# A change to a kernel

A Trainium2 kernel in Tile for eight cores. Each change is traced through the code before it is run; then its result is given, and at the end why.

## The inputs

From the reference program:

~~~python
D_MODEL = 2048
BATCH = 1
SEQ = 512
DEPTH = 1
GRID_W = 64
ROPE_THETA = 10000.0
Q_BLOCK = 128
RMS_EPS = 1e-6
MLA_HEADS = 8
MLA_Q_RANK = 512
MLA_KV_RANK = 256
MLA_NOPE_DIM = 128
MLA_ROPE_DIM = 64
MLA_V_DIM = 128
GQA_HEADS = 8
GQA_KV_HEADS = 2
GQA_HEAD_DIM = 128
GQA_GROUP = GQA_HEADS // GQA_KV_HEADS
N_EXPERTS = 16
EC_CAPACITY = 2
EXPERT_FF = 1024
IN_WIDTHS = (
    MLA_Q_RANK,
    MLA_KV_RANK,
    MLA_ROPE_DIM,
    GQA_HEADS * GQA_HEAD_DIM,
    GQA_KV_HEADS * GQA_HEAD_DIM,
    GQA_KV_HEADS * GQA_HEAD_DIM,
    D_MODEL,
    D_MODEL,
)
IN_COLS = sum(IN_WIDTHS)
IN_SPLITS = tuple(int(s) for s in np.cumsum(IN_WIDTHS)[:-1])
kernel_name = "hybrid_mla_gqa_axial_ec_moe_encoder"
_drawn_inputs = setup_float32
def setup_float32(seed: int = 0) -> dict:
    key = jax.random.key(0)
    ks = jax.random.split(key, 24)
    f32 = jnp.float32
    L = DEPTH
    def w(k, shape, fan_in):
        return jax.random.normal(k, shape, f32) * (fan_in ** -0.5)
    def gain(k, shape):
        return 1.0 + 0.02 * jax.random.normal(k, shape, f32)
    return {
        "x": jax.random.normal(ks[0], (BATCH, SEQ, D_MODEL), f32),
        "c": jax.random.normal(ks[1], (BATCH, D_MODEL), f32),
        "w_ada": w(ks[2], (L, D_MODEL, 6 * D_MODEL), D_MODEL),
        "b_ada": 0.02 * jax.random.normal(ks[3], (L, 6 * D_MODEL), f32),
        "g_mix": gain(ks[4], (L, D_MODEL)),
        "w_in": w(ks[5], (L, D_MODEL, IN_COLS), D_MODEL),
        "g_cq": gain(ks[6], (L, MLA_Q_RANK)),
        "g_ckv": gain(ks[7], (L, MLA_KV_RANK)),
        "w_uq": w(ks[8], (L, MLA_Q_RANK, MLA_HEADS * (MLA_NOPE_DIM + MLA_ROPE_DIM)), MLA_Q_RANK),
        "w_ukv": w(ks[9], (L, MLA_KV_RANK, MLA_HEADS * (MLA_NOPE_DIM + MLA_V_DIM)), MLA_KV_RANK),
        "g_qn": gain(ks[10], (L, GQA_HEAD_DIM)),
        "g_kn": gain(ks[11], (L, GQA_HEAD_DIM)),
        "w_br_a": w(ks[12], (L, MLA_HEADS * MLA_V_DIM, D_MODEL), MLA_HEADS * MLA_V_DIM),
        "w_br_b": w(ks[13], (L, GQA_HEADS * GQA_HEAD_DIM, D_MODEL), GQA_HEADS * GQA_HEAD_DIM),
        "w_out": w(ks[14], (L, D_MODEL, D_MODEL), D_MODEL),
        "g_ffn": gain(ks[15], (L, D_MODEL)),
        "w_router": w(ks[16], (L, D_MODEL, N_EXPERTS), D_MODEL),
        "w_e_gate": w(ks[17], (L, N_EXPERTS, D_MODEL, EXPERT_FF), D_MODEL),
        "w_e_up": w(ks[18], (L, N_EXPERTS, D_MODEL, EXPERT_FF), D_MODEL),
        "w_e_down": w(ks[19], (L, N_EXPERTS, EXPERT_FF, D_MODEL), EXPERT_FF),
        "g_final": gain(ks[20], (D_MODEL,)),
    }
def setup_float32(seed=0):
    import zlib
    import numpy as np
    out = dict(_drawn_inputs(seed))
    spreads = {}
    factors = {'g_mix': 6.085,
     'g_cq': 8.0,
     'g_ckv': 8.0,
     'g_qn': 8.0,
     'g_kn': 7.905,
     'g_ffn': 2.917,
     'g_final': 2.875}
    for name, (base, spread) in spreads.items():
        noise = np.random.default_rng([zlib.crc32(name.encode()), seed]).standard_normal(out[name].shape)
        drawn = base * np.exp(spread * noise) if base else spread * noise
        out[name] = __import__('jax').numpy.asarray(drawn.astype(out[name].dtype))
    for name, factor in factors.items():
        out[name] = (out[name] * factor).astype(out[name].dtype)
    return out
def setup_inputs():
    return {k: jnp.asarray(v).astype(jnp.bfloat16) for k, v in setup_float32(0).items()}
~~~

## The kernel

This version passes the check below. Parts that the changes do not touch are left out, as marked.

~~~python
import numpy as np
import concourse.bass as bass
from concourse import mybir
BF = mybir.dt.bfloat16
F16 = mybir.dt.float16
F32 = mybir.dt.float32
AF = mybir.ActivationFunctionType
OP = mybir.AluOpType
AX = mybir.AxisListType
EIGHT = ("core_a", "core_b", "hbm")
GROUPS = [list(range(8))]
EPS = 1e-6
def input_shard_spec():
    return {
        "g_cq": (None, EIGHT),
        "g_ckv": (None, EIGHT),
        "w_e_gate": (None, EIGHT, None, None),
        "w_e_up": (None, EIGHT, None, None),
        "w_e_down": (None, EIGHT, None, None),
    }
def _tables():
    t = np.arange(512)
    f = (10000.0 ** (-np.arange(32, dtype=np.float32) / 32)).astype(np.float32)
    def ang(pos):
        return pos.astype(np.float32)[:, None] * f[None, :]
    a1, ar, ac = ang(t), ang(t // 64), ang(t % 64)
    tab = np.stack(
        [np.cos(ar), np.cos(ac), np.sin(ar), np.sin(ac), np.cos(a1), np.sin(a1)], 1
    )
    return np.ascontiguousarray(
        tab.reshape(4, 128, 192).transpose(1, 0, 2).astype(np.float32)
    )
def _consts():
    i = np.arange(128)
    pair = np.zeros((128, 128), np.float32)
    pair[i, i] = 1
    pair[i, (i + 64) % 128] = 1
    tri = (i[None, :] < i[:, None]).astype(np.float32)
    iota = np.tile(np.arange(64, dtype=np.float32)[None], (128, 1))
    ind = np.zeros((128, 2), np.float32)
    ind[0:64, 0] = 1
    ind[64:96, 1] = 1
    return np.concatenate([pair, tri, iota, ind], 1)
def kernel(tc, ins, outs):
    nc = tc.nc
    out = outs[0][0]
    pid = nc.sync.partition_id()
    vpid = nc.vector.partition_id()
    tabs_d = nc.inline_tensor(_tables(), name="rope_tabs")
    idn_d = nc.inline_tensor(np.eye(128, dtype=np.float32), name="idn_tab")
    cst_d = nc.inline_tensor(_consts(), name="cst_tab")
    from contextlib import ExitStack
    es = ExitStack()
    with es:
# ... lines 55 to 57 left out
        def ps(dtype=F32, tag="ps"):
            return pp.tile(
                [128, 512 if dtype == F32 else 1024], dtype, tag=tag, bufs=6 if tag == "ps" else 2, name=tag
            )
        uid = [0]
        def wt(shape, dtype, tag=None, bufs=1):
            uid[0] += 1
            nm = f"{tag or 't'}_{uid[0]}"
            return cpool.tile(shape, dtype, tag=tag or nm, bufs=bufs, name=nm)
        def at(kb, shape, dtype):
            uid[0] += 1
            nm = f"ar{kb}_{uid[0]}".replace(".", "p")
            return arena.tile(shape, dtype, tag=nm, bufs=1, name=nm, offset=int(kb * 1024))
        def act(o, i, func=AF.Copy, **kw):
            return nc.scalar.activation(o, i, func, **kw)
        def vts(o, i, s1, op0, s2=None, op1=None, eng=None, **kw):
            e = eng or nc.vector
            if op1 is None:
                return e.tensor_scalar(o, i, s1, None, op0, **kw)
            return e.tensor_scalar(o, i, s1, s2, op0, op1, **kw)
        def vtt(o, a, b, op, eng=None):
            return (eng or nc.vector).tensor_tensor(o, a, b, op)
        def vstt(o, a, s, b, op0, op1, **kw):
            return nc.vector.scalar_tensor_tensor(o, a, s, b, op0, op1, **kw)
        mm = nc.tensor.matmul
        tr = nc.tensor.transpose
        chain = []
        SYNC = mybir.DependencyInfo(
            mybir.DependencyClass.Sync, mybir.DependencyReason.DATA
        )
        def wload(o, i, k=3, free=False):
            d = nc.sync.dma_start(out=o, in_=i)
            if free:
                return d
            if k and len(chain) >= k:
                tc.add_manual_dep(d.ins, chain[-k].ins.name, SYNC, reason="throttle")
            chain.append(d)
            return d
        def group(dsts):
            return tc.collective(replica_groups=GROUPS, shared_outs=[d[:] for d in dsts], sems=len(dsts))
        def send(cc, j, pairs, **kw):
            inc = 0
            for d, s in pairs:
                inc += cc.remote_dma_broadcast_einops(d, s, remote_sem=cc.sems[j], **kw)
            cc.wait_inc(cc.sems[j], inc, acquire=[d for d, _ in pairs])
        AG = dict(repeat="R p f -> S p R f")
        def rstd_pow(o, ss, scale):
            vts(o, ss, scale, OP.mult, EPS, OP.add)
            nc.gpsimd.tensor_tensor(o, o, mhalf[:, 0 : o.shape[1]], OP.pow)
        idn = wt([128, 128], F32)
        mhalf = wt([128, 16], F32)
        nc.gpsimd.memset(mhalf[:], -0.5)
        xbf = at(0, [128, 4, 2048], BF)
        xr = ins["x"][0].rearrange("(t p) c -> t p c", p=128)
        rows = wt([128, 128], BF)
        for a, b, nm in ((0, 16, "c"), (16, 112, "b_ada"), (112, 128, "g_mix")):
            wload(rows[a:b], ins[nm][0].rearrange("(t p) -> t p", p=128), free=True)
        nc.scalar.dma_start(out=idn[:], in_=idn_d[:, :])
        for t in range(4):
            wload(xbf[:, t], xr[t], k=0)
        wada1 = at(16, [128, 16, 2, 256], BF)
        wadar = ins["w_ada"][0].rearrange("(t p) c -> p t c", p=128)
        for kk in range(2):
            for j in range(2):
                wload(
                    wada1[:, kk * 8 : kk * 8 + 8, j],
                    wadar[:, kk * 8 : kk * 8 + 8, bass.ds(pid * 256 + j * 2048, 256)],
                    k=0,
                )
        wz = at(160, [128, 16, 264], BF)
        wv = at(168.25, [128, 16, 128], BF)
        winr = ins["w_in"][0].rearrange("(t p) c -> p t c", p=128)
        kvh = pid // 4
        for kk in range(2):
            s = slice(kk * 8, kk * 8 + 8)
            wload(wz[:, s, 96:224], winr[:, s, bass.ds(pid * 128 + 832, 128)], k=2)
            wload(wz[:, s, 0:64], winr[:, s, bass.ds(pid * 64, 64)], k=2)
            wload(wz[:, s, 64:96], winr[:, s, bass.ds(pid * 32 + 512, 32)], k=2)
            wload(wz[:, s, 224:232], winr[:, s, bass.ds(pid * 8 + 768, 8)], k=2)
            wload(wz[:, s, 232:264], winr[:, s, bass.ds(pid * 32 + 1856, 32)], k=2)
        tabs = at(176, [128, 4, 6, 32], F32)
        wload(tabs[:].rearrange("p t a f -> p t (a f)"), tabs_d[:, :, :], k=2)
        gqk = wt([128, 2, 128], BF)
        wload(gqk[:, 0], ins["g_qn"].broadcast_to([128, 128]), free=True)
        wload(gqk[:, 1], ins["g_kn"].broadcast_to([128, 128]), free=True)
        gA = wt([96, 1], BF)
        wload(gA[0:64], ins["g_cq"].rearrange("a b -> b a"), free=True)
        wload(gA[64:96], ins["g_ckv"].rearrange("a b -> b a"), free=True)
        cst = wt([128, 322], F32)
        wload(cst[:], cst_d[:, :], free=True)
        pairt, tri, iota, ind = cst[:, 0:128], cst[:, 128:256], cst[:, 256:320], cst[0:96, 320:322]
        wload(wv[:], winr[:, :, bass.ds(kvh * 128 + 2112, 128)], k=2)
        wuq = at(172.5, [128, 4, 192], BF)
        wukv = at(174, [128, 2, 256], BF)
        for s in range(4):
            wload(
                wuq[:, s],
                ins["w_uq"][0].rearrange("(R s p) c -> s R p c", R=8, s=4)[s][
                    :, :, bass.ds(pid * 192, 192)
                ],
                k=2,
            )
        for s in range(2):
            wload(
                wukv[:, s],
                ins["w_ukv"][0].rearrange("(R s p) c -> s R p c", R=8, s=2)[s][
                    :, :, bass.ds(pid * 256, 256)
                ],
                k=2,
            )
        wada2 = at(32, [128, 4, 16, 256], BF)
        for j in range(4):
            for kk in range(2):
                s = slice(kk * 8, kk * 8 + 8)
                wload(wada2[:, j, s], wadar[:, s, bass.ds(pid * 256 + (2 + j) * 2048, 256)])
        wg = at(64, [128, 16, 512], BF)
        for j in range(2):
            for kk in range(2):
                s = slice(kk * 8, kk * 8 + 8)
                wload(
                    wg[:, s, j * 256 : (j + 1) * 256],
                    winr[:, s, bass.ds(pid * 256 + 2368 + j * 2048, 256)],
                )
        wrt = wt([128, 16, 16], BF)
# ... lines 182 to 211 left out
        wzero = wt([128, 512], BF)
        nc.gpsimd.memset(wzero[:], 0.0)
        pw = ps(tag="pg")
        for _ in range(16):
# ... lines 216 to 224 left out
        scf = wt([128, 16], F32)
        vstt(scf[:], th[:], 1.0, cols[:, 0:16], OP.add, OP.mult)
        vts(scf[:], scf[:], 0.5, OP.mult)
        sc2 = wt([128, 16, 2], F16)
        nc.vector.tensor_copy(sc2[:, :, 0], scf[:])
        vtt(sc2[:, :, 1], scf[:], sc2[:, :, 0], OP.subtract)
        b3 = cols[:].rearrange("p (s t) -> p s t", t=16)
        idh = wt([128, 128], F16)
        nc.vector.tensor_copy(idh[:], idn[:])
        rstdx = wt([128, 4], F32)
        jk = at(112, [128, 2048], BF)
        xnT = at(128, [128, 16, 512], F32)
        for t in range(4):
            r = rstdx[:, t : t + 1]
            act(jk[:], xbf[:, t], AF.Square, accum_out=r)
            rstd_pow(r, r, 1.0 / 2048)
            dgh = wt([128, 128], BF, tag="dgh", bufs=2)
            dgl = wt([128, 128], BF, tag="dgl", bufs=2)
            vts(dgh[:], idn[:], r, OP.mult)
            vstt(dgl[:], idn[:], r, dgh[:], OP.mult, OP.subtract)
            for g in range(4):
                p = ps()
                for j in range(4):
                    k = g * 4 + j
                    for i, d in enumerate((dgh, dgl)):
                        mm(
                            p[:, j * 128 : (j + 1) * 128],
                            lhsT=xbf[:, t, k * 128 : (k + 1) * 128],
                            rhs=d[:],
                            start=i == 0,
# ... lines 255 to 263 left out
        def modcols(w, o, tag="ps"):
            p = ps(tag=tag)
            for ct in range(2):
                for k in range(16):
                    mm(
                        p[:, ct * 2 : ct * 2 + 2],
                        lhsT=w(k, ct),
                        rhs=sc2[:, k],
                        start=k == 0,
                        stop=k == 15,
                    )
            nc.vector.tensor_reduce(o, p[:, 0:4].rearrange("p (c h) -> p c h", h=2), AX.X, OP.add)
        mall = wt([128, 8, 4], F32)
        with group([mall]) as cc:
            for j in range(2):
                modcols(lambda k, ct: wada1[:, k, j, ct * 128 : (ct + 1) * 128], mown[:, j * 2 : j * 2 + 2])
            send(cc, 0, [(mall[:], mown[:])], **AG)
        shc = wt([128, 16], F32)
        ac = wt([128, 16], F32)
        mv = mall[:].rearrange("p r (j c) -> p j r c", j=2)
        vtt(shc[:].rearrange("p (r c) -> p r c", c=2), mv[:, 0], b3[:, 1].rearrange("p (r c) -> p r c", c=2), OP.add)
        vtt(ac[:].rearrange("p (r c) -> p r c", c=2), mv[:, 1], b3[:, 2].rearrange("p (r c) -> p r c", c=2), OP.add)
        vstt(ac[:], ac[:], 1.0, b3[:, 7], OP.add, OP.mult)
        gneg = at(175, [128, 2, 128], F32)
        vts(gneg[:], gqk[:], -1.0, OP.mult, eng=nc.gpsimd)
        T1 = [at(182 + 2 * j, [128, 4, 128], F32) for j in range(2)]
        T2 = [at(186 + 2 * j, [128, 4, 128], F32) for j in range(2)]
        for j in range(2):
            for h in range(2):
                v = lambda a: a.rearrange("p t (a h f) -> p t a h f", a=2, h=2)[:, :, :, h]
                g = lambda a, hh: a[:, j].rearrange("p (a h f) -> p a h f", a=2, h=2)[:, :, hh].unsqueeze(1).broadcast_to([128, 4, 2, 32])
                vtt(v(T1[j][:]), tabs[:, :, 0:2], g(gqk, h), OP.mult, eng=nc.gpsimd)
# ... lines 296 to 301 left out
        lat = es_lat.enter_context(group([cqT, ckvT, ssall, kall]))
# ... lines 303 to 333 left out
        for t in range(4):
            (act if t % 2 else nc.vector.tensor_copy)(qk[0][:, t], zp[t][:, 0:128])
        pss = ps()
        for t in range(4):
            mm(pss[:, t * 2 : t * 2 + 2], lhsT=sq[:, t * 128 : (t + 1) * 128], rhs=ind, start=True, stop=True)
        ssm = wt([128, 8], F32)
        nc.vector.tensor_copy(ssm[:], pss[:, 0:8])
        am = amine[:].rearrange("p a b -> p (a b)")
        send(lat, 0, [(cqT[:], am[0:64])], repeat="R (s p) f -> S (R p) s f", sizes=dict(s=4, p=16))
        send(lat, 1, [(ckvT[:], am[64:96])], repeat="R (s p) f -> S (R p) s f", sizes=dict(s=2, p=16))
        send(lat, 2, [(ssall[:], ssm[:])], **AG)
        send(lat, 3, [(kall[:], kko[:].rearrange("p a b -> p (a b)"))], **AG)
        es_lat.close()
        GU = []
        def gu_load(e, hf):
            for nm in ("w_e_gate", "w_e_up"):
                r = ins[nm][0, e].rearrange("(t p) c -> p t c", p=128)
                w = at(16 * len(GU), [128, 16, 512], BF)
                for i in range(4):
                    wload(w[:, i * 4 : i * 4 + 4], r[:, i * 4 : i * 4 + 4, hf * 512 : (hf + 1) * 512])
                GU.append(w)
        DN = []
        DSLOT = [160, 168, 128, 136, 0, 8, 16, 24]
        def dn_load(c):
            for e in range(2):
                r = ins["w_e_down"][0, e].rearrange("(t p) (h j c) -> p t h j c", p=128, h=2, j=4)
                w = at(DSLOT[len(DN)], [128, 8, 2, 256], BF)
                for h in range(2):
                    wload(w[:, :, h], r[:, :, h, c])
                DN.append(w)
        vh = at(153, [128, 4, 128], F16)
        va = at(154, [128, 4, 128], F16)
        sg = at(149, [128, 4, 512], F16)
        def gate(m):
            p = ps(tag="pg")
            for k in range(16):
                mm(p[:], lhsT=wg[:, k, m * 128 : (m + 1) * 128], rhs=hhi[:, k], start=k == 0, stop=k == 15)
                if k % 4 == 3 and k < 15:
                    yield
            act(sg[:, m], p[:], AF.Tanh, scale=0.5)
            yield
        def vproj():
            p = ps(tag="pg")
# ... lines 377 to 389 left out
        def modrest():
            for j in range(4):
                modcols(lambda k, ct: wada2[:, j, k, ct * 128 : (ct + 1) * 128], mc[:, j], tag="pg")
                yield
        def chain_of(*gens):
            for g in gens:
                yield from g
        filler = chain_of(vproj(), modrest(), gate(0), gate(1), gate(2), gate(3))
        def fill(n):
            for _ in range(n):
                if next(filler, 0) is None:
                    continue
        fill(4)
        def halves(z, h):
            return z.rearrange("p (x h f) -> p x h f", h=2, f=32)[:, :, h]
        def rope_big(j, rows_scale=None):
            rt2 = at(190, [128, 512], F32)
            tmq = at(192, [128, 512], F32)
            z = qk[j][:].rearrange("p t f -> p (t f)")
            t2 = T2[j][:].rearrange("p t f -> p (t f)")
            for h in range(2):
                vtt(halves(rt2[:], h), halves(z, 1 - h), halves(t2, h), OP.mult, eng=nc.gpsimd)
            vtt(tmq[:], z, T1[j][:].rearrange("p t f -> p (t f)"), OP.mult)
            vtt(z, tmq[:], rt2[:], OP.add)
        def sumsq(j, o):
            jq = at(192, [128, 4, 128], F32)
            act(jq[:].rearrange("p t f -> p (t f)"), qk[j][:].rearrange("p t f -> p (t f)"), AF.Square)
            nc.vector.tensor_reduce(o, jq[:], AX.X, OP.add)
        SPL = dict(qh=112, kh=114, qnh=116, knh=118, qrh=120, krh=122)
        def split(src, n, name):
            d = at(SPL[name], [n, 2, 512], F16)
            act(d[:, 0], src[0:n, :])
            vtt(d[:, 1], src[0:n, :], d[:, 0], OP.subtract)
            return d
# ... lines 424 to 540 left out
        att = es_att.enter_context(group([oaall, oball]))
        def scores(hd, t):
            pairs, scale = heads[hd][0:2]
            S = ps()
# ... lines 545 to 563 left out
        def ptrans(hd, t, pe, dg):
            pt = ps()
            for k in range(4):
                mm(pt[:, k * 128 : (k + 1) * 128], lhsT=pe[:, k * 128 : (k + 1) * 128], rhs=dg[:], start=True, stop=True)
            dst = PTs[hd][:, :, t * 128 : (t + 1) * 128]
            s = pt[:].rearrange("p (k q) -> p k q", k=4)
            if t % 2:
                act(dst, s)
            else:
                nc.vector.tensor_copy(dst, s)
        def finish_head(hd):
            _, _, v, oT, oall = heads[hd]
            o = ps()
            for k in range(4):
                mm(o[:], lhsT=v[:, k], rhs=PTs[hd][:, k], start=k == 0, stop=k == 3)
            act(oT[:], o[:])
            send(att, hd, [(oall[:], oT[:])], **AG)
        units = [(hd, t) for hd in range(2) for t in range(4)]
        prev = None
        for u in units:
            cur = (u, scores(*u))
# ... lines 585 to 587 left out
                if prev[0] == (0, 3):
                    finish_head(0)
            prev = cur
        fill(2)
        ptrans(*prev[0], *prev[1])
        finish_head(1)
        es_att.close()
        fill(100)
        gu_load(1, 0)
        for j, s in enumerate((3, 4, 5, 6)):
            vtt(mc[:, j], mc[:, j], b3[:, s, bass.ds(vpid * 2, 2)], OP.add)
        m24 = wt([128, 2, 2], F32)
        nc.vector.tensor_copy(m24[:, 0], mc[:, 1])
        nc.vector.tensor_copy(m24[:, 1], mc[:, 3])
        m24a = wt([128, 8, 4], F32)
        es_m = ExitStack()
        mall2 = [at(112 + 8 * m, [128, 8, 512], F16) for m in range(2)]
        mrg = es_m.enter_context(group([m24a, *mall2]))
        send(mrg, 0, [(m24a[:], m24[:].rearrange("p a b -> p (a b)"))], **AG)
        rv2 = wt([128, 2, 2], F32)
        vts(rv2[:, 0], mc[:, 0], 0.5, OP.mult)
        vstt(rv2[:, 1], mc[:, 2], 1.0, gffn_own[:], OP.add, OP.mult)
        prow = ps(tag="pg")
        for j in range(2):
            for ct in range(2):
                mm(prow[:, j * 256 + ct * 128 : j * 256 + (ct + 1) * 128], lhsT=rv2[:, j, ct : ct + 1].broadcast_to([128, 128]), rhs=idn[:], start=True, stop=True)
        mrow = at(182, [128, 2, 256], F32)
        nc.vector.tensor_copy(mrow[:].rearrange("p a b -> p (a b)"), prow[:])
        sh2 = wt([128, 16], F32)
        gt2c = wt([128, 16], F32)
        nc.vector.tensor_copy(sh2[:].rearrange("p (r c) -> p r c", c=2), m24a[:, :, 0:2])
        nc.vector.tensor_copy(gt2c[:].rearrange("p (r c) -> p r c", c=2), m24a[:, :, 2:4])
        wrf = at(184, [128, 16, 16], F32)
        nc.gpsimd.tensor_copy(wrf[:], wrt[:])
        wrf_own = wt([128, 2, 16], F32)
        nc.gpsimd.tensor_copy(wrf_own[:], wrt_own[:])
        xown = at(186, [128, 4, 256], BF)
        wload(xown[:], ins["x"][0][:, bass.ds(pid * 256, 256)].rearrange("(t p) c -> p t c", p=128))
        srs = wt([128, 4], F32)
        vts(srs[:], rstdx[:], 1.0, OP.min)
        pab = [[ps(), ps()] for _ in range(2)]
        for br, oall in ((0, oaall), (1, oball)):
            for m in range(2):
                for R in range(8):
                    mm(pab[br][m][:], lhsT=wbr[:, br, R, m * 128 : (m + 1) * 128], rhs=oall[:, R], start=R == 0, stop=R == 7)
        for m in range(2):
            t1 = at(176, [128, 512], F32)
            vstt(t1[:], sg[:, m], 1.0, pab[0][m][:], OP.add, OP.mult)
            t2 = at(178, [128, 512], F32)
            vstt(t2[:], sg[:, 2 + m], 1.0, pab[1][m][:], OP.add, OP.mult)
            mo = at(180 + m, [128, 512], F16)
            vtt(mo[:], t1[:], t2[:], OP.add)
            send(mrg, 1 + m, [(mall2[m][:], mo[:])], **AG)
        es_m.close()
        p = ps()
        for k in range(16):
            mm(p[:, 0:16], lhsT=sh2[:, k : k + 1].broadcast_to([128, 128]), rhs=wrf[:, k], start=k == 0, stop=k == 15)
        shr = wt([128, 16], F32)
        nc.vector.tensor_copy(shr[:], p[:, 0:16])
        gt2 = at(188, [128, 2048], F16)
        for g in range(4):
            p = ps()
            for j in range(4):
                k = g * 4 + j
                mm(p[:, j * 128 : (j + 1) * 128], lhsT=gt2c[:, k : k + 1].broadcast_to([128, 128]), rhs=idn[:], start=True, stop=True)
            act(gt2[:, g * 512 : (g + 1) * 512], p[:])
        x1 = at(160, [128, 4, 256], F32)
        x1g = at(164, [128, 4, 256], F32)
        x1h = at(168, [128, 4, 256], F16)
# ... lines 657 to 659 left out
        lga = at(172, [128, 8, 68], F32)
        x1s = at(145, [64, 8, 256], F32)
        es_x = ExitStack()
        xc = es_x.enter_context(group([lga, xall, x1s]))
# ... lines 664 to 674 left out
        for t in range(4):
            vtt(x1[:, t], po[t][:, 0:256], mrow[:, 0], OP.mult)
            vtt(x1[:, t], x1[:, t], xown[:, t], OP.add)
            vtt(x1g[:, t], x1[:, t], mrow[:, 1], OP.mult)
            act(jx[:], x1[:, t], AF.Square, accum_out=lgo[:, t, 16:17])
            pt = ps(tag="pg")
            for j in range(2):
                tr(pt[:, j * 128 : (j + 1) * 128], x1g[:, t, j * 128 : (j + 1) * 128], idn[:])
            xgT = at(170 + t % 2, [128, 256], F32)
            act(xgT[:], pt[:, 0:256])
            pl = ps()
            for j in range(2):
                mm(pl[:, 0:16], lhsT=xgT[:, j * 128 : (j + 1) * 128], rhs=wrf_own[:, j], start=j == 0, stop=j == 1)
            nc.vector.tensor_copy(lgo[:, t, 0:16], pl[:, 0:16])
            act(x1h[:, t], x1g[:, t], AF.Copy, scale=srs[:, t : t + 1])
        send(xc, 0, [(lga[:], lgo[:].rearrange("p a b -> p (a b)"))], **AG)
        send(xc, 1, [(xall[:], x1h[:].rearrange("p a b -> p (a b)"))], **AG)
        send(xc, 2, [(x1s[:], x1[:])], rearrange="R (S p) t c -> S (t p) R c", sizes=dict(p=16))
        es_x.close()
        gu_load(1, 1)
        lgs = wt([128, 4, 17], F32)
        nc.vector.tensor_reduce(lgs[:].rearrange("p a b -> p (a b)"), lga[:].rearrange("p r c -> p c r"), AX.X, OP.add)
        r2 = wt([128, 4], F32)
        vts(r2[:], lgs[:, :, 16], 1.0 / 2048, OP.mult, EPS, OP.add)
        nc.gpsimd.tensor_tensor(r2[:], r2[:], mhalf[:, 0:4], OP.pow)
        lg = wt([128, 4, 16], F32)
        vtt(lg[:], lgs[:, :, 0:16], r2[:].unsqueeze(2).broadcast_to([128, 4, 16]), OP.mult)
        vtt(lg[:], lg[:], shr[:].unsqueeze(1).broadcast_to([128, 4, 16]), OP.add)
        lm = wt([128, 4], F32)
        nc.vector.tensor_reduce(lm[:], lg[:], AX.X, OP.max)
        vtt(lg[:], lg[:], lm[:].unsqueeze(2).broadcast_to([128, 4, 16]), OP.subtract)
        act(lg[:], lg[:], AF.Exp)
        ls = wt([128, 4], F32)
        nc.vector.tensor_reduce(ls[:], lg[:], AX.X, OP.add)
        nc.vector.reciprocal(ls[:], ls[:])
        aff = wt([128, 4, 2], F32)
        vtt(aff[:], lg[:, :, bass.ds(vpid * 2, 2)], ls[:].unsqueeze(2).broadcast_to([128, 4, 2]), OP.mult)
        rsr = wt([128, 4], F32)
        nc.vector.reciprocal(rsr[:], srs[:])
        vtt(rsr[:], rsr[:], r2[:], OP.mult)
        cnt = wt([128, 4, 2, 3], F32)
        nc.gpsimd.memset(cnt[:], 0.0)
        jc = at(144, [128, 512], F16)
        for e in range(2):
            prw = ps()
            for t in range(4):
                mm(prw[:, t * 128 : (t + 1) * 128], lhsT=aff[:, t, e : e + 1].broadcast_to([128, 128]), rhs=idn[:], start=True, stop=True)
            pr_ = prw
            prw = at((186, 192)[e], [128, 512], F32)
            act(prw[:], pr_[:])
            for t in range(4):
                a = aff[:, t, e : e + 1]
                q = t * 128
                if t:
                    vts(jc[:, 0:q], prw[:, 0:q], a, OP.is_ge, 0.0, OP.add, accum_out=cnt[:, t, e, 0:1])
                vts(jc[:, q:512], prw[:, q:512], a, OP.is_gt, 0.0, OP.add, accum_out=cnt[:, t, e, 1:2])
                vstt(jc[:, q : q + 128], prw[:, q : q + 128], a, tri, OP.is_equal, OP.mult, accum_out=cnt[:, t, e, 2:3])
        x1t = at(182, [128, 4, 256], F32)
        for h in range(2):
            nc.sync.dma_start(out=x1t[h * 64 : (h + 1) * 64], in_=x1s[:, h * 4 : h * 4 + 4])
        dn_load(0)
        rank = wt([128, 4, 2], F32)
        nc.vector.tensor_reduce(rank[:], cnt[:], AX.X, OP.add)
        S1 = at(153, [128, 4, 128], F16)
        S2 = at(154, [128, 4, 128], F16)
        for t in range(4):
            for e in range(2):
                vts(S1[:, t, e * 64 : (e + 1) * 64], iota, rank[:, t, e : e + 1], OP.is_equal, rsr[:, t : t + 1], OP.mult)
        for t in range(4):
            for e in range(2):
                vts(S2[:, t, e * 64 : (e + 1) * 64], iota, rank[:, t, e : e + 1], OP.is_equal, aff[:, t, e : e + 1], OP.mult, eng=nc.gpsimd)
        xg = at(178, [128, 16, 128], F16)
        for g in range(4):
            p = ps()
            for j in range(4):
                d = g * 4 + j
                for t in range(4):
                    c0 = t * 256 + (d % 2) * 128
                    mm(
                        p[:, j * 128 : (j + 1) * 128],
                        lhsT=xall[:, d // 2, c0 : c0 + 128],
                        rhs=S1[:, t],
                        start=t == 0,
                        stop=t == 3,
                    )
            for j in range(4):
                d = g * 4 + j
                if j % 2:
                    act(xg[:, d], p[:, j * 128 : (j + 1) * 128], AF.Identity, bias=sh2[:, d : d + 1])
                else:
                    vts(xg[:, d], p[:, j * 128 : (j + 1) * 128], sh2[:, d : d + 1], OP.add)
        dn_load(1)
        acts = []
        for e in range(2):
            atl = at(156 + e, [128, 8, 64], F16)
            for hf in range(2):
                gv, uv = GU[e * 4 + hf * 2], GU[e * 4 + hf * 2 + 1]
                pg, pu = ps(), ps()
                for w, p in ((gv, pg), (uv, pu)):
                    for f in range(4):
                        for d in range(16):
                            mm(
                                p[:, f * 64 : (f + 1) * 64],
                                lhsT=w[:, d, f * 128 : (f + 1) * 128],
# ... lines 779 to 795 left out
        gfin = at(72, [128, 1024], BF)
        gfr = ins["g_final"].rearrange("(o h c) -> o h c", o=1, h=2)
        for h in range(2):
            wload(gfin[h * 64 : (h + 1) * 64], gfr[:, h].broadcast_to([64, 1024]), free=True)
        gt2v = gt2[:].rearrange("p (h i c) -> p h i c", h=2, i=4)
        xo = at(68, [128, 1024], F32)
        ssf = wt([128, 4], F32)
        x1v = x1t[:].rearrange("p r c -> p (r c)")
        rvs = [at(48 + 4 * c, [128, 8, 256], F16) for c in range(4)]
        es_r = ExitStack()
        rsc = es_r.enter_context(group(rvs))
        for c in range(4):
            p = ps()
            for e in range(2):
                for f in range(8):
                    mm(
                        p[e * 64 : (e + 1) * 64, :],
                        lhsT=acts[e][:, f],
                        rhs=DN[2 * c + e][:, f],
                        start=f == 0,
                        stop=f == 7,
                    )
            y = at(176 + c % 2, [128, 512], F16)
            vtt(y[:].rearrange("p (h c) -> p h c", h=2), p[:].rearrange("p (h c) -> p h c", h=2), gt2v[:, :, c], OP.mult)
            part = at(144 + 4 * (c % 2), [128, 2, 4, 256], F16)
            for t in range(4):
                p = ps()
                mm(p[:], lhsT=S2T[:, t * 128 : (t + 1) * 128], rhs=y[:], start=True, stop=True)
                dst = part[:, :, t]
                s = p[:].rearrange("p (h c) -> p h c", h=2)
                if t % 2:
                    act(dst, s)
                else:
                    nc.vector.tensor_copy(dst, s)
            send(
                rsc,
                c,
                [(rvs[c][h * 64 : (h + 1) * 64], part[:, h]) for h in range(2)],
                rearrange="R (S p) t c -> S (t p) R c",
                sizes=dict(p=16),
            )
        es_r.close()
        fall = at(80, [128, 8, 1024], BF)
        es_f = ExitStack()
        fc = es_f.enter_context(group([fall]))
        for c in range(4):
            pr = ps(tag="pg")
            for R in range(8):
                mm(pr[:, 0:256], lhsT=idh[:], rhs=rvs[c][:, R], start=R == 0, stop=R == 7)
            cs = slice(c * 256, (c + 1) * 256)
            vtt(xo[:, cs], pr[:, 0:256], x1v[:, cs], OP.add)
            act(jx[:], xo[:, cs], AF.Square, accum_out=ssf[:, c : c + 1])
        sst2 = wt([128, 1], F32)
        nc.vector.tensor_reduce(sst2[:], ssf[:], AX.X, OP.add)
        p = ps()
        mm(p[:, 0:1], lhsT=pairt, rhs=sst2[:], start=True, stop=True)
        rf = wt([128, 1], F32)
        rstd_pow(rf[:], p[:, 0:1], 1.0 / 2048)
        fo = at(64, [128, 1024], BF)
        vstt(fo[:], xo[:], rf[:], gfin[:], OP.mult, OP.mult)
        send(fc, 0, [(fall[:], fo[:])], **AG)
        es_f.close()
        ov = out.rearrange("(t s p) (h c) -> h t p s c", t=4, s=8, h=2)
        for h in range(2):
            for t in range(4):
                q = h * 64 + t * 16
                (nc.sync, nc.scalar)[t % 2].dma_start(out=ov[h, t], in_=fall[q : q + 16])
~~~

## The check

Each version is built for the chip and then run in the instruction-level simulator with its race detector on. The run must end, and the outputs must be finite and agree with the reference within bounds. A version can fail by a data race, a semaphore race, a deadlock, NaN or inf, wrong values, a read of memory that it has not written, or a refusal by the build. The simulator fills memory that was never written with NaN and refuses most reads of bytes that still belong to an earlier tile. Tile gives a tile its slot at its first write; tiles of one tag take their slots in the order in which the code first writes them, while other ready work may be reordered; a deadlock over slots is found when the kernel is built.

## Change 1, to the kernel above

~~~diff
--- before.py
+++ after.py
@@ -35,7 +35,7 @@
     pair = np.zeros((128, 128), np.float32)
     pair[i, i] = 1
     pair[i, (i + 64) % 128] = 1
-    tri = (i[None, :] < i[:, None]).astype(np.float32)
+    tri = (i[None, :] > i[:, None]).astype(np.float32)
     iota = np.tile(np.arange(64, dtype=np.float32)[None], (128, 1))
     ind = np.zeros((128, 2), np.float32)
     ind[0:64, 0] = 1
@@ -85,21 +85,36 @@
         SYNC = mybir.DependencyInfo(
             mybir.DependencyClass.Sync, mybir.DependencyReason.DATA
         )
-        def wload(o, i, k=3, free=False):
+        def nbytes(ap):
+            n = 2
+            for d in ap.shape:
+                n *= d
+            return n
+        def wload(o, i, k=1250000, free=False, after=None):
             d = nc.sync.dma_start(out=o, in_=i)
-            if free:
-                return d
-            if k and len(chain) >= k:
-                tc.add_manual_dep(d.ins, chain[-k].ins.name, SYNC, reason="throttle")
-            chain.append(d)
+            n = nbytes(o)
+            if after is not None:
+                tc.add_manual_dep(d.ins, after.ins.name, SYNC, reason="order")
+            if not free:
+                left = k - n
+                for p, m in reversed(chain):
+                    left -= m
+                    if left < 0:
+                        tc.add_manual_dep(d.ins, p.ins.name, SYNC, reason="throttle")
+                        break
+            chain.append((d, n))
             return d
         def group(dsts):
             return tc.collective(replica_groups=GROUPS, shared_outs=[d[:] for d in dsts], sems=len(dsts))
+        pend = {}
         def send(cc, j, pairs, **kw):
             inc = 0
             for d, s in pairs:
                 inc += cc.remote_dma_broadcast_einops(d, s, remote_sem=cc.sems[j], **kw)
-            cc.wait_inc(cc.sems[j], inc, acquire=[d for d, _ in pairs])
+            pend.setdefault(id(cc), []).append((j, inc, [d for d, _ in pairs]))
+        def settle(cc):
+            for j, inc, ds in pend.pop(id(cc)):
+                cc.wait_inc(cc.sems[j], inc, acquire=ds)
         AG = dict(repeat="R p f -> S p R f")
         def rstd_pow(o, ss, scale):
             vts(o, ss, scale, OP.mult, EPS, OP.add)
@@ -114,7 +129,7 @@
             wload(rows[a:b], ins[nm][0].rearrange("(t p) -> t p", p=128), free=True)
         nc.scalar.dma_start(out=idn[:], in_=idn_d[:, :])
         for t in range(4):
-            wload(xbf[:, t], xr[t], k=0)
+            wload(xbf[:, t], xr[t], free=True)
         wada1 = at(16, [128, 16, 2, 256], BF)
         wadar = ins["w_ada"][0].rearrange("(t p) c -> p t c", p=128)
         for kk in range(2):
@@ -122,7 +137,7 @@
                 wload(
                     wada1[:, kk * 8 : kk * 8 + 8, j],
                     wadar[:, kk * 8 : kk * 8 + 8, bass.ds(pid * 256 + j * 2048, 256)],
-                    k=0,
+                    free=True,
                 )
         wz = at(160, [128, 16, 264], BF)
         wv = at(168.25, [128, 16, 128], BF)
@@ -130,13 +145,13 @@
         kvh = pid // 4
         for kk in range(2):
             s = slice(kk * 8, kk * 8 + 8)
-            wload(wz[:, s, 96:224], winr[:, s, bass.ds(pid * 128 + 832, 128)], k=2)
-            wload(wz[:, s, 0:64], winr[:, s, bass.ds(pid * 64, 64)], k=2)
-            wload(wz[:, s, 64:96], winr[:, s, bass.ds(pid * 32 + 512, 32)], k=2)
-            wload(wz[:, s, 224:232], winr[:, s, bass.ds(pid * 8 + 768, 8)], k=2)
-            wload(wz[:, s, 232:264], winr[:, s, bass.ds(pid * 32 + 1856, 32)], k=2)
+            wload(wz[:, s, 96:224], winr[:, s, bass.ds(pid * 128 + 832, 128)])
+            wload(wz[:, s, 0:64], winr[:, s, bass.ds(pid * 64, 64)])
+            wload(wz[:, s, 64:96], winr[:, s, bass.ds(pid * 32 + 512, 32)])
+            wload(wz[:, s, 224:232], winr[:, s, bass.ds(pid * 8 + 768, 8)])
+            wload(wz[:, s, 232:264], winr[:, s, bass.ds(pid * 32 + 1856, 32)])
         tabs = at(176, [128, 4, 6, 32], F32)
-        wload(tabs[:].rearrange("p t a f -> p t (a f)"), tabs_d[:, :, :], k=2)
+        wload(tabs[:].rearrange("p t a f -> p t (a f)"), tabs_d[:, :, :])
         gqk = wt([128, 2, 128], BF)
         wload(gqk[:, 0], ins["g_qn"].broadcast_to([128, 128]), free=True)
         wload(gqk[:, 1], ins["g_kn"].broadcast_to([128, 128]), free=True)
@@ -146,7 +161,7 @@
         cst = wt([128, 322], F32)
         wload(cst[:], cst_d[:, :], free=True)
         pairt, tri, iota, ind = cst[:, 0:128], cst[:, 128:256], cst[:, 256:320], cst[0:96, 320:322]
-        wload(wv[:], winr[:, :, bass.ds(kvh * 128 + 2112, 128)], k=2)
+        wload(wv[:], winr[:, :, bass.ds(kvh * 128 + 2112, 128)])
         wuq = at(172.5, [128, 4, 192], BF)
         wukv = at(174, [128, 2, 256], BF)
         for s in range(4):
@@ -155,7 +170,6 @@
                 ins["w_uq"][0].rearrange("(R s p) c -> s R p c", R=8, s=4)[s][
                     :, :, bass.ds(pid * 192, 192)
                 ],
-                k=2,
             )
         for s in range(2):
             wload(
@@ -163,7 +177,6 @@
                 ins["w_ukv"][0].rearrange("(R s p) c -> s R p c", R=8, s=2)[s][
                     :, :, bass.ds(pid * 256, 256)
                 ],
-                k=2,
             )
         wada2 = at(32, [128, 4, 16, 256], BF)
         for j in range(4):
@@ -235,8 +248,9 @@
         jk = at(112, [128, 2048], BF)
         xnT = at(128, [128, 16, 512], F32)
         for t in range(4):
+            act(jk[:], xbf[:, t], AF.Square, accum_out=rstdx[:, t : t + 1])
+        for t in range(4):
             r = rstdx[:, t : t + 1]
-            act(jk[:], xbf[:, t], AF.Square, accum_out=r)
             rstd_pow(r, r, 1.0 / 2048)
             dgh = wt([128, 128], BF, tag="dgh", bufs=2)
             dgl = wt([128, 128], BF, tag="dgl", bufs=2)
@@ -278,6 +292,7 @@
             for j in range(2):
                 modcols(lambda k, ct: wada1[:, k, j, ct * 128 : (ct + 1) * 128], mown[:, j * 2 : j * 2 + 2])
             send(cc, 0, [(mall[:], mown[:])], **AG)
+            settle(cc)
         shc = wt([128, 16], F32)
         ac = wt([128, 16], F32)
         mv = mall[:].rearrange("p r (j c) -> p j r c", j=2)
@@ -343,14 +358,15 @@
         send(lat, 1, [(ckvT[:], am[64:96])], repeat="R (s p) f -> S (R p) s f", sizes=dict(s=2, p=16))
         send(lat, 2, [(ssall[:], ssm[:])], **AG)
         send(lat, 3, [(kall[:], kko[:].rearrange("p a b -> p (a b)"))], **AG)
+        settle(lat)
         es_lat.close()
         GU = []
-        def gu_load(e, hf):
+        def gu_load(e, hf, after=None):
             for nm in ("w_e_gate", "w_e_up"):
                 r = ins[nm][0, e].rearrange("(t p) c -> p t c", p=128)
                 w = at(16 * len(GU), [128, 16, 512], BF)
                 for i in range(4):
-                    wload(w[:, i * 4 : i * 4 + 4], r[:, i * 4 : i * 4 + 4, hf * 512 : (hf + 1) * 512])
+                    wload(w[:, i * 4 : i * 4 + 4], r[:, i * 4 : i * 4 + 4, hf * 512 : (hf + 1) * 512], after=after)
                 GU.append(w)
         DN = []
         DSLOT = [160, 168, 128, 136, 0, 8, 16, 24]
@@ -591,6 +607,7 @@
         fill(2)
         ptrans(*prev[0], *prev[1])
         finish_head(1)
+        settle(att)
         es_att.close()
         fill(100)
         gu_load(1, 0)
@@ -615,8 +632,6 @@
         nc.vector.tensor_copy(mrow[:].rearrange("p a b -> p (a b)"), prow[:])
         sh2 = wt([128, 16], F32)
         gt2c = wt([128, 16], F32)
-        nc.vector.tensor_copy(sh2[:].rearrange("p (r c) -> p r c", c=2), m24a[:, :, 0:2])
-        nc.vector.tensor_copy(gt2c[:].rearrange("p (r c) -> p r c", c=2), m24a[:, :, 2:4])
         wrf = at(184, [128, 16, 16], F32)
         nc.gpsimd.tensor_copy(wrf[:], wrt[:])
         wrf_own = wt([128, 2, 16], F32)
@@ -638,7 +653,10 @@
             mo = at(180 + m, [128, 512], F16)
             vtt(mo[:], t1[:], t2[:], OP.add)
             send(mrg, 1 + m, [(mall2[m][:], mo[:])], **AG)
+        settle(mrg)
         es_m.close()
+        nc.vector.tensor_copy(sh2[:].rearrange("p (r c) -> p r c", c=2), m24a[:, :, 0:2])
+        nc.vector.tensor_copy(gt2c[:].rearrange("p (r c) -> p r c", c=2), m24a[:, :, 2:4])
         p = ps()
         for k in range(16):
             mm(p[:, 0:16], lhsT=sh2[:, k : k + 1].broadcast_to([128, 128]), rhs=wrf[:, k], start=k == 0, stop=k == 15)
@@ -686,17 +704,22 @@
             for j in range(2):
                 mm(pl[:, 0:16], lhsT=xgT[:, j * 128 : (j + 1) * 128], rhs=wrf_own[:, j], start=j == 0, stop=j == 1)
             nc.vector.tensor_copy(lgo[:, t, 0:16], pl[:, 0:16])
-            act(x1h[:, t], x1g[:, t], AF.Copy, scale=srs[:, t : t + 1])
+            x1_last = act(x1h[:, t], x1g[:, t], AF.Copy, scale=srs[:, t : t + 1])
         send(xc, 0, [(lga[:], lgo[:].rearrange("p a b -> p (a b)"))], **AG)
         send(xc, 1, [(xall[:], x1h[:].rearrange("p a b -> p (a b)"))], **AG)
         send(xc, 2, [(x1s[:], x1[:])], rearrange="R (S p) t c -> S (t p) R c", sizes=dict(p=16))
+        settle(xc)
         es_x.close()
-        gu_load(1, 1)
+        gu_load(1, 1, after=x1_last)
+        pw = ps(tag="pg")
+        for _ in range(20):
+            mm(pw[:], lhsT=wzero[:, 0:128], rhs=wzero[:], start=True, stop=True)
         lgs = wt([128, 4, 17], F32)
+        r2 = wt([128, 4], F32)
+        lgv = lga[:].rearrange("p r (t c) -> p t c r", c=17)
+        nc.vector.tensor_reduce(r2[:], lgv[:, :, 16], AX.X, OP.add)
+        rstd_pow(r2[:], r2[:], 1.0 / 2048)
         nc.vector.tensor_reduce(lgs[:].rearrange("p a b -> p (a b)"), lga[:].rearrange("p r c -> p c r"), AX.X, OP.add)
-        r2 = wt([128, 4], F32)
-        vts(r2[:], lgs[:, :, 16], 1.0 / 2048, OP.mult, EPS, OP.add)
-        nc.gpsimd.tensor_tensor(r2[:], r2[:], mhalf[:, 0:4], OP.pow)
         lg = wt([128, 4, 16], F32)
         vtt(lg[:], lgs[:, :, 0:16], r2[:].unsqueeze(2).broadcast_to([128, 4, 16]), OP.mult)
         vtt(lg[:], lg[:], shr[:].unsqueeze(1).broadcast_to([128, 4, 16]), OP.add)
@@ -712,37 +735,48 @@
         rsr = wt([128, 4], F32)
         nc.vector.reciprocal(rsr[:], srs[:])
         vtt(rsr[:], rsr[:], r2[:], OP.mult)
-        cnt = wt([128, 4, 2, 3], F32)
-        nc.gpsimd.memset(cnt[:], 0.0)
-        jc = at(144, [128, 512], F16)
+        one = wt([128, 1], F16)
+        nc.vector.memset(one[:], 1.0)
+        rank = wt([128, 4, 2], F32)
         for e in range(2):
             prw = ps()
             for t in range(4):
                 mm(prw[:, t * 128 : (t + 1) * 128], lhsT=aff[:, t, e : e + 1].broadcast_to([128, 128]), rhs=idn[:], start=True, stop=True)
-            pr_ = prw
-            prw = at((186, 192)[e], [128, 512], F32)
-            act(prw[:], pr_[:])
+            row = at((186, 192)[e], [128, 512], F32)
+            act(row[:], prw[:])
+            G = at(160 + 5 * e, [128, 4, 640], F16)
+            for u in range(4):
+                a = aff[:, u, e : e + 1]
+                q = u * 128
+                vts(G[:, u, 0 : q + 128], row[:, 0 : q + 128], a, OP.is_lt)
+                if u < 3:
+                    vts(G[:, u, q + 128 : 512], row[:, q + 128 : 512], a, OP.is_le)
+                vstt(G[:, u, 512:640], row[:, q : q + 128], a, tri, OP.is_equal, OP.mult)
+            prk = ps(tag="pg")
             for t in range(4):
-                a = aff[:, t, e : e + 1]
-                q = t * 128
-                if t:
-                    vts(jc[:, 0:q], prw[:, 0:q], a, OP.is_ge, 0.0, OP.add, accum_out=cnt[:, t, e, 0:1])
-                vts(jc[:, q:512], prw[:, q:512], a, OP.is_gt, 0.0, OP.add, accum_out=cnt[:, t, e, 1:2])
-                vstt(jc[:, q : q + 128], prw[:, q : q + 128], a, tri, OP.is_equal, OP.mult, accum_out=cnt[:, t, e, 2:3])
+                for u in range(4):
+                    mm(prk[:, t : t + 1], lhsT=G[:, u, t * 128 : (t + 1) * 128], rhs=one[:], start=u == 0, stop=False)
+                mm(prk[:, t : t + 1], lhsT=G[:, t, 512:640], rhs=one[:], start=False, stop=True)
+            nc.vector.tensor_copy(rank[:, :, e], prk[:, 0:4])
         x1t = at(182, [128, 4, 256], F32)
         for h in range(2):
             nc.sync.dma_start(out=x1t[h * 64 : (h + 1) * 64], in_=x1s[:, h * 4 : h * 4 + 4])
         dn_load(0)
-        rank = wt([128, 4, 2], F32)
-        nc.vector.tensor_reduce(rank[:], cnt[:], AX.X, OP.add)
         S1 = at(153, [128, 4, 128], F16)
         S2 = at(154, [128, 4, 128], F16)
-        for t in range(4):
-            for e in range(2):
-                vts(S1[:, t, e * 64 : (e + 1) * 64], iota, rank[:, t, e : e + 1], OP.is_equal, rsr[:, t : t + 1], OP.mult)
-        for t in range(4):
-            for e in range(2):
-                vts(S2[:, t, e * 64 : (e + 1) * 64], iota, rank[:, t, e : e + 1], OP.is_equal, aff[:, t, e : e + 1], OP.mult, eng=nc.gpsimd)
+        b8 = lambda a: a.unsqueeze(2).broadcast_to([128, 8, 64])
+        oneh = at(144, [128, 4, 128], F16)
+        vtt(
+            oneh[:].rearrange("p t (e s) -> p (t e) s", e=2),
+            iota.unsqueeze(1).broadcast_to([128, 8, 64]),
+            b8(rank[:].rearrange("p t e -> p (t e)")),
+            OP.is_equal,
+        )
+        for t in range(4):
+            if t < 2:
+                vts(S1[:, t], oneh[:, t], rsr[:, t : t + 1], OP.mult)
+            else:
+                act(S1[:, t], oneh[:, t], AF.Copy, scale=rsr[:, t : t + 1])
         xg = at(178, [128, 16, 128], F16)
         for g in range(4):
             p = ps()
@@ -763,6 +797,9 @@
                     act(xg[:, d], p[:, j * 128 : (j + 1) * 128], AF.Identity, bias=sh2[:, d : d + 1])
                 else:
                     vts(xg[:, d], p[:, j * 128 : (j + 1) * 128], sh2[:, d : d + 1], OP.add)
+        for t in range(4):
+            for e in range(2):
+                act(S2[:, t, e * 64 : (e + 1) * 64], oneh[:, t, e * 64 : (e + 1) * 64], AF.Copy, scale=aff[:, t, e : e + 1])
         dn_load(1)
         acts = []
         for e in range(2):
@@ -804,7 +841,7 @@
         rvs = [at(48 + 4 * c, [128, 8, 256], F16) for c in range(4)]
         es_r = ExitStack()
         rsc = es_r.enter_context(group(rvs))
-        for c in range(4):
+        def down(c):
             p = ps()
             for e in range(2):
                 for f in range(8):
@@ -815,8 +852,14 @@
                         start=f == 0,
                         stop=f == 7,
                     )
+            return p
+        pd = down(0)
+        for c in range(4):
+            p = pd
             y = at(176 + c % 2, [128, 512], F16)
             vtt(y[:].rearrange("p (h c) -> p h c", h=2), p[:].rearrange("p (h c) -> p h c", h=2), gt2v[:, :, c], OP.mult)
+            if c < 3:
+                pd = down(c + 1)
             part = at(144 + 4 * (c % 2), [128, 2, 4, 256], F16)
             for t in range(4):
                 p = ps()
@@ -834,6 +877,7 @@
                 rearrange="R (S p) t c -> S (t p) R c",
                 sizes=dict(p=16),
             )
+        settle(rsc)
         es_r.close()
         fall = at(80, [128, 8, 1024], BF)
         es_f = ExitStack()
@@ -854,6 +898,7 @@
         fo = at(64, [128, 1024], BF)
         vstt(fo[:], xo[:], rf[:], gfin[:], OP.mult, OP.mult)
         send(fc, 0, [(fall[:], fo[:])], **AG)
+        settle(fc)
         es_f.close()
         ov = out.rearrange("(t s p) (h c) -> h t p s c", t=4, s=8, h=2)
         for h in range(2):
~~~

### Trace

**Step 1. Hunks in order.**
- `tri` flips from f<p to f>p.
- `wload` gets a byte window, `after=`, and a chain of `(d, n)` that also holds free loads.
- `send` records its waits in `pend`; `settle` issues them.
- The x and first w_ada loads become `free=True`; the `k=2` arguments go.
- The four Squares run ahead of the normalisation loop.
- `settle` is added for cc, lat, att, mrg, xc, rsc and fc. `gu_load` takes `after`. The `sh2`/`gt2c` copies move below `settle(mrg)`.
- `x1_last` is named, and 20 matmuls go into a "pg" tile. `r2` is reduced straight from `lga`.
- Ranks come from G tiles (arena 160, 165), `prk` ("pg") and `one`. S1/S2 come from `oneh` at 144.
- `down(c)` is pipelined one ahead.

**Step 2. The throttle.** Does anything still treat a chain entry as a bare instruction? The only printed users are `reversed(chain)` and `chain.append((d, n))`. First `wz` load: n = 128·16·128·2 = 524288, left = 725712. The preceding w_ada entries are 128·8·256·2 = 524288 each, so left goes to 201424, then negative: the edge goes to the second one back. A middle trip, a gu piece, is 128·4·512·2 = 524288, so again two back. With too few entries the loop ends without an edge. Every edge points to an earlier load, and `after` to an earlier activation, so these edges alone form no cycle. `x1_last` needs loads written before it, not `gu_load(1, 1)`. F32 loads are undercounted, which alters timing only. An omitted call passing a small k would just wait on the newest entry.

**Step 3. Deferred waits.** For each group, is a received tile read before its settle?
- cc: `mall` is read after the with block; its settle is inside.
- lat: sends 0 to 3 are adjacent, with settle directly after.
- att: `oaall` and `oball` are first read in the `pab` loop, after `settle(att)`.
- mrg: `m24a` was read between send 0 and the merge. Both copies now follow `settle(mrg)`, and the first readers of `sh2` and `gt2c` are the matmuls below.
- xc, rsc and fc: `lga`, `xall`, `x1s`, `rvs` and `fall` are read after settling.

Each `j` has its own `cc.sems[j]`, and `pop` issues each wait once. No wait can be met by another send's increment.

**Step 4. Sources reused with no wait between.** In rsc, `part` for c=2 takes 144 again, as c=0 did. Previously a wait stood between. That wait counted arrivals here, not the end of this core's reads for its peers, so it never protected the source by itself. The send names `part[:, h]` as an operand, so the tile's release depends on that accessor. c=2 therefore waits for send 0's read, and send 0 needs nothing from settle. This rests on the remote send being tracked as a reader; the Trainium skill does not say how its completion is followed, so a little risk stays.

**Step 5. RMS parts.** Each Square writes its own `rstdx` column before the pow on it. `jk` is rewritten by one engine and never read. `lga` is [128,8,68] with 68 = 4·17; `lgv[:, :, 16]` is [128,4,8], and its X reduction gives [128,4]. `rstd_pow` does the same arithmetic as the lines it replaces, with `mhalf[:, 0:4]`. `lgs` is written before `lg` reads it. GpSimd touches only SBUF in the pow.

**Step 6. Rank values.** Let i be the partition token of block u and j the column token. Token i precedes j if its value is greater, or equal with i<j.
- u=0: columns 0..127 test row<a, columns 128..511 test row<=a. Ties with later blocks count, as they should.
- u=2, q=256: columns 0..383 strict, 384..511 non-strict.
- u=3: columns 0..511 strict, no second write. All 512 columns are written.

The own-block tie term is equality times `tri`, which must have column>partition: this is the flipped `tri`. The old form put j on partitions and needed f<p. The printed ranking has no other use of `tri`.

`prk[:, t]` is the sum over i of G[i, t·128+m], so m is token j on partitions, matching `rank[:, t, e]`. Counts up to 511 accumulate in fp32 from 0/1 fp16, so they are exact.

**Step 7. PSUM flags in `prk`.** Column t opens with start at u=0, runs u=1..3, then the tie matmul with start False and stop True. Start for t=1 clears the bits of the whole bank, as the Trainium skill's PSUM page states, but column 0 is then complete and its data remains. Could t=1,u=0 move ahead of t=0,u=3 while G[3] is unfinished? Two TensorE instructions in one bank of a tensor keep queue order, so the groups do not interleave. Stationary G is fp16 [128,128], moving `one` fp16 [128,1], output fp32: legal. `one` is memset first.

**Step 8. Space for G.** 4·640·2 = 5120 bytes: e=0 spans 160–165, e=1 165–170. Earlier occupants are `x1` (160–164), `x1g` (164–168) and `x1h` (168–170), last read by the loop and the xc sends. `lga` starts at 172. Could an unseen tile be live there? `dn_load(0)`, written right after the ranking, takes 160–176, so a tile read later in code likely avoids that range already. The `dn_load(0)` DMA waits for the G readers.

`row` at 186–188 and 192–194 keeps the old places, clear of `x1t` (182–186) and `gt2` (188–192). `oneh` is 1 KiB at 144, the place of `jc`, and ends where `x1s` begins at 145.

**Step 9. One-hot and S tiles.** `iota` [128,64] broadcast to [128,8,64] is compared with `rank` flattened (t e). `oneh` viewed as (t e) s puts expert e at e·64, as in the old S1. S1 scales by `rsr[:, t]` on VectorE for t=0,1 and ScalarE for t=2,3; all four are written before the gather. S2 is written for all 8 (t,e) before `dn_load(1)`; its printed consumer `S2T` is used later, its construction being left out. `oneh` remains until then; `part` takes 144 afterwards.

**Step 10. Tags and pipeline.** The 20 matmuls write a "pg" tile nobody reads; a later "pg" tile that takes its slot waits, for that slot, only for those writes. `wzero` has its own tag and was memset. For `down`: c=0 writes pd0, then `y`, then pd1, then four `p` tiles. That is at most pd1 plus the rotating ones in 6 slots. pd0 is freed by the `vtt`, which needs nothing later, so no slot cycle. c=3 calls no `down(4)`. The two halves of `p` sit in different quadrants, so their starts do not clear one another.

**Step 11. Weighing.** No fault was found. The riskiest new access is `part` at 144 rewritten for c=2 with no wait after send 0, closed by the send's operand `part[:, h]` being an accessor on which the release depends. Next is the bank-wide clear in `prk`, closed by `start=u == 0` groups running in queue order. The forecast is that the version passes, with residual doubt about the deferred waits inside the collective.

Verdict before the run: it passes the check (chance of passing: 83 in 100).

### Result

The version passed the check.

## Why change 1 passed

A near version failed with a data race:

~~~text
concourse.bass_interp.WorkerRaceCondition: Worker process crashed during simulation: 2 (exit code 1), 3 (exit code 1), 4 (exit code 1), 5 (exit code 1), 8 (exit code 1)
Worker 2 raised bass_rust.RaceCondition: Multi-core race on t_167_1459: prior op issued by core 1, current op issued by core 1 (detected on core 1)
READ(t_167_1459) without proper synchronization with prior op WRITE(t_167_1459) that updates collective_7_88 to 2, but this READ only waited on collective_7_88 >= 0.
[cut]
~~~

From that version to this one:

~~~diff
--- before.py
+++ after.py
@@ -633,6 +633,4 @@
         sh2 = wt([128, 16], F32)
         gt2c = wt([128, 16], F32)
-        nc.vector.tensor_copy(sh2[:].rearrange("p (r c) -> p r c", c=2), m24a[:, :, 0:2])
-        nc.vector.tensor_copy(gt2c[:].rearrange("p (r c) -> p r c", c=2), m24a[:, :, 2:4])
         wrf = at(184, [128, 16, 16], F32)
         nc.gpsimd.tensor_copy(wrf[:], wrt[:])
@@ -658,4 +656,6 @@
         settle(mrg)
         es_m.close()
+        nc.vector.tensor_copy(sh2[:].rearrange("p (r c) -> p r c", c=2), m24a[:, :, 0:2])
+        nc.vector.tensor_copy(gt2c[:].rearrange("p (r c) -> p r c", c=2), m24a[:, :, 2:4])
         p = ps()
         for k in range(16):
~~~

The most fragile spot is a received buffer read before its wait is declared. The old `send` called `cc.wait_inc` at once; the new one only records it in `pend`, and `settle` declares it. As called here, `wait_inc` executes nothing: it makes later accesses of the buffers in `acquire=` wait for the count. A read coded before `settle` therefore gets no wait, even though the send precedes it. This rule comes from the tools' settled behaviour, and the message agrees with it.

The near version differs only in the two `m24a` copies into `sh2` and `gt2c`. There they stood after send 0 on `mrg` but before `settle(mrg)`. Its message reports a READ that "only waited on collective_7_88 >= 0" against a WRITE that raises the count to 2. The buffer is likely `m24a`: the `t_` prefix is what `wt` gives an untagged tile, and these copies are all that moved. Here both copies follow `settle(mrg)`, and their first readers, the matmuls on `sh2` and `gt2c`, come later still. In the passing kernel the immediate wait inside `send` protected the copies at their old place. The other printed reads of received tiles also follow their settle.

On a chip. No chip run of this version is shown, and a pass in the simulator leaves that open.

The trace in hindsight. The forecast was right. Step 3 decided it: "Both copies now follow `settle(mrg)`".

Step 2 is false at "First `wz` load: n = 128·16·128·2 = 524288, left = 725712". The slice `s` holds 8 blocks, so n is 128·8·128·2 = 262144 and left is 987856. It then falls to 463568 and -60720, so the edge still goes two back.

Step 4 is false at "Previously a wait stood between". As called here, `wait_inc` holds no engine, and `part` was not in `acquire=`, so nothing of it ordered `part`.

The pass settles, for the simulator only, the doubts about `part` and the deferred waits. Step 9 left the construction of `S2T` open, as it is not printed.

To carry over. When a change defers `wait_inc` from the send to a later call, list each buffer in `acquire=` and check that every read of it is coded after that call.
